# A change to a kernel

A Trainium2 kernel in Tile. Each change is traced through the code before it is run; then its result is given, and at the end why.

## The inputs

From the reference program:

~~~python
D_MODEL = 1024
BATCH = 1
SEQ = 256
DEPTH = 2
EPS = 1e-6
D_FF = 4 * D_MODEL
CONV_CH = D_MODEL // 2
CONV_WIDTH = 31
ATTN_HEAD_DIM = 64
ATTN_HEADS = (D_MODEL // 2) // ATTN_HEAD_DIM
ATTN_WIDTH = ATTN_HEADS * ATTN_HEAD_DIM
MOBA_BLOCK = 256
MOBA_TOP_K = 3
MOBA_Q_CHUNK = 32
AB_IN_WIDTH = 2 * CONV_CH + 3 * ATTN_WIDTH
AB_OUT_WIDTH = CONV_CH + ATTN_WIDTH
LRU_WIDTH = D_MODEL
LRU_HEADS = 8
LRU_BLOCK = LRU_WIDTH // LRU_HEADS
LRU_CONV_WIDTH = 4
LRU_C = 8.0
N_EVEN = (DEPTH + 1) // 2
N_ODD = DEPTH // 2
kernel_name = "hybrid_conformer_moba_rglru_block"
_drawn_inputs = setup_inputs
def setup_inputs(seed: int = 0) -> dict:
    key = jax.random.key(seed)
    ks = iter(jax.random.split(key, 32))
    f32 = jnp.float32
    def nrm(shape, fan_in):
        return jax.random.normal(next(ks), shape, f32) * (fan_in ** -0.5)
    def gain(shape):
        return 1.0 + 0.02 * jax.random.normal(next(ks), shape, f32)
    def bias(shape):
        return 0.01 * jax.random.normal(next(ks), shape, f32)
    x = jax.random.normal(next(ks), (BATCH, SEQ, D_MODEL), f32)
    a_c = jax.random.uniform(next(ks), (N_ODD, LRU_WIDTH), f32, 0.9, 0.999)
    a_base = a_c ** (1.0 / LRU_C)
    lam = jnp.log(a_base) - jnp.log1p(-a_base)
    return {
        "x": x,
        "mix_norm": gain((DEPTH, D_MODEL)),
        "mlp_norm": gain((DEPTH, D_MODEL)),
        "w_up": nrm((DEPTH, D_MODEL, D_FF), D_MODEL),
        "w_down": nrm((DEPTH, D_FF, D_MODEL), D_FF),
        "ab_w_in": nrm((N_EVEN, D_MODEL, AB_IN_WIDTH), D_MODEL),
        "ab_conv_w": nrm((N_EVEN, CONV_WIDTH, CONV_CH), CONV_WIDTH),
        "ab_ln_g": gain((N_EVEN, CONV_CH)),
        "ab_ln_b": bias((N_EVEN, CONV_CH)),
        "ab_w_out": nrm((N_EVEN, AB_OUT_WIDTH, D_MODEL), AB_OUT_WIDTH),
        "c_w_in": nrm((N_ODD, D_MODEL, 2 * LRU_WIDTH), D_MODEL),
        "c_conv_w": nrm((N_ODD, LRU_CONV_WIDTH, LRU_WIDTH), LRU_CONV_WIDTH),
        "c_conv_b": bias((N_ODD, LRU_WIDTH)),
        "c_w_r": nrm((N_ODD, LRU_HEADS, LRU_BLOCK, LRU_BLOCK), LRU_BLOCK),
        "c_b_r": bias((N_ODD, LRU_HEADS, LRU_BLOCK)),
        "c_w_i": nrm((N_ODD, LRU_HEADS, LRU_BLOCK, LRU_BLOCK), LRU_BLOCK),
        "c_b_i": bias((N_ODD, LRU_HEADS, LRU_BLOCK)),
        "c_lambda": lam,
        "c_w_out": nrm((N_ODD, LRU_WIDTH, D_MODEL), LRU_WIDTH),
        "final_norm": gain((D_MODEL,)),
    }
def setup_inputs(seed=0):
    import zlib
    import numpy as np
    out = dict(_drawn_inputs(seed))
    spreads = {}
    factors = {'mix_norm': 2.85,
     'ab_ln_g': 14.1,
     'ab_ln_b': 27.884,
     'c_conv_b': 23.405,
     'c_b_r': 64.0,
     'c_b_i': 81.824,
     'final_norm': 23.476,
     'mlp_norm': 5.207}
    for name, (base, spread) in spreads.items():
        noise = np.random.default_rng([zlib.crc32(name.encode()), seed]).standard_normal(out[name].shape)
        drawn = base * np.exp(spread * noise) if base else spread * noise
        out[name] = __import__('jax').numpy.asarray(drawn.astype(out[name].dtype))
    for name, factor in factors.items():
        out[name] = (out[name] * factor).astype(out[name].dtype)
    return out
~~~

## The kernel

This version passes the check below.

~~~python
from collections import deque
from contextlib import ExitStack
import concourse.bass as bass
import concourse.tile as tile
from concourse import mybir
from concourse._compat import with_exitstack
from concourse.masks import make_identity
F32 = mybir.dt.float32
F32R = mybir.dt.float32r
AF = mybir.ActivationFunctionType
OP = mybir.AluOpType
P = 128
S = 256
D = 1024
KD = D // P
NF = 4096 // P
CONVW = 31
EPS = 1e-6
BIG = 1e30
NRAW = 4
NSPL = 8
LOOK = 3
WARM = (8, 2, 6)
MLP_SHARE = 1
UNIT = 2620
TAP = 396
@with_exitstack
def hybrid_trunk(ctx, tc, x, mix_norm, mlp_norm, w_up, w_down, ab_w_in, ab_conv_w, ab_ln_g, ab_ln_b,
                 ab_w_out, c_w_in, c_conv_w, c_conv_b, c_w_r, c_b_r, c_w_i, c_b_i, c_lambda,
                 c_w_out, final_norm, out):
    nc = tc.nc
    V, A, G, T = nc.vector, nc.scalar, nc.gpsimd, nc.tensor
    consts = ctx.enter_context(tc.tile_pool(name="consts", bufs=1))
    raws = ctx.enter_context(tc.tile_pool(name="raws", bufs=NRAW))
    spl = ctx.enter_context(tc.tile_pool(name="spl", bufs=NSPL))
    act = ctx.enter_context(tc.tile_pool(name="act", bufs=1))
    work = ctx.enter_context(tc.tile_pool(name="work", bufs=2))
    psum = ctx.enter_context(tc.tile_pool(name="psum", bufs=4, space=bass.MemoryType.PSUM))
    ctx.enter_context(tc.manual_schedule(engines={mybir.EngineType.PE,mybir.EngineType.SP}))
    stages = []
    def open_stage(name):
        e = ExitStack()
        stages.append((e, e.enter_context(tc.tile_pool(name=name, bufs=1, reuse_waits="tile"))))
    def close_stage():
        stages.pop()[0].close()
    def st(tag, shape=(P, S), bufs=1):
        return stages[-1][1].tile(list(shape), F32, name=tag, tag=tag, bufs=bufs)
    def bank(tag):
        return psum.tile([P, 512], F32, name="bank" + tag, tag="bank" + tag)
    def wk(tag, shape=(P, S), dt=F32, bufs=2):
        return work.tile(list(shape), dt, name=tag, tag=tag, bufs=bufs)
    open_stage("conv")
    z = st("z", (P, 4, CONVW - 1 + S))
    y = [st(f"y{c}") for c in range(4)]
    ysum = st("ysum")
    gts = [st(f"gt{i}") for i in range(2)]
    open_stage("start")
    pieces, units = [], []
    raw, WH, WL = {}, {}, {}
    at = {"dma": 0, "split": 0}
    share = [0]
    def piece(kind, ap, n):
        pieces.append((kind, ap, n))
        first = len(units)
        for j in range(n):
            units.append((len(pieces) - 1, j))
        return list(range(first, first + n))
    def cols(w, c0, n):
        return piece("k", w.rearrange("(k p) c -> p k c", p=P)[:, :, c0 * P:(c0 + n) * P], n)
    def rows(ap, n=1):
        return piece("r", ap, n)
    def issue(part=None):
        p = at["dma"]
        if p >= len(pieces):
            return
        kind, ap, n = pieces[p]
        a = ap.shape[1]
        lo, hi = part or (0, a)
        if lo == 0:
            raw[p] = raws.tile([P, 2048], F32, name="raw")
        dst = raw[p][:, :n * 1024].rearrange("p (a b) -> p a b", a=a)
        nc.sync.dma_start(dst[:, lo:hi], ap[:, lo:hi])
        if hi == a:
            at["dma"] = p + 1
    def split_next(parts=2):
        u = at["split"]
        at["split"] = u + 1
        p, j = units[u]
        kind, _, n = pieces[p]
        if kind == "k":
            src = raw[p][:, :n * 1024].rearrange("p (k c) -> p k c", k=KD)[:, :, j * P:(j + 1) * P]
        else:
            src = raw[p][:, j * 1024:(j + 1) * 1024].rearrange("p (k c) -> p k c", k=KD)
        wh = spl.tile([P, KD, P], F32R, name="wh")
        wl = spl.tile([P, KD, P], F32R, name="wl")
        st = KD // parts
        for h in range(parts):
            s = slice(h * st, (h + 1) * st)
            A.activation(wh[:, s], src[:, s], AF.Copy)
            eng = G if share[0] > (u * parts + h) % 4 else V
            eng.tensor_tensor(wl[:, s], src[:, s], wh[:, s].bitcast(F32), op=OP.subtract)
        WH[u], WL[u] = wh, wl
        if j == n - 1:
            issue()
    spent = set()
    def ahead(u, parts=2):
        while at["split"] <= min(u, len(units) - 1):
            if at["split"] >= NSPL and at["split"] - NSPL not in spent:
                return
            split_next(parts)
    def weights(u):
        ahead(u)
        assert u in WH, u
        spent.add(u)
        return WH[u], WL[u]
    w_in = ab_w_in[0]
    u_gate, u_val, u_q, u_k, u_o = {}, {}, {}, {}, {}
    wv = w_in.rearrange("(k p) c -> p k c", p=P)[:, :, 2048:2560]
    for c in (0, 1):
        u_gate[c], = cols(w_in, 4 + c, 1)
        u_val[c], = cols(w_in, c, 1)
    u_q[0], u_q[1] = cols(w_in, 8, 2)
    u_k[0], u_k[1] = cols(w_in, 12, 2)
    for c in (2, 3):
        u_gate[c], = cols(w_in, 4 + c, 1)
        u_val[c], = cols(w_in, c, 1)
        if c == 2:
            u_q[c], = cols(w_in, 8 + c, 1)
            u_k[c], = cols(w_in, 12 + c, 1)
    u_v = rows(wv[:, 0:4], 2) + rows(wv[:, 4:8], 2)
    u_q[3], = cols(w_in, 11, 1)
    u_k[3], = cols(w_in, 15, 1)
    wo = ab_w_out[0].rearrange("(k p) c -> p k c", p=P)
    o_order = [4, 5, 6, 7, 0, 1, 2, 3]
    for i in range(0, 8, 2):
        a = o_order[i]
        u_o[a], u_o[a + 1] = rows(wo[:, a:a + 2], 2)
    def mlp_units(layer):
        up, dn = {}, {}
        wd = w_down[layer].rearrange("(f p) c -> p f c", p=P)
        for f in range(0, NF + 4, 2):
            if f < NF:
                up[f], up[f + 1] = cols(w_up[layer], f, 2)
            if f >= 4:
                dn[f - 4], dn[f - 3] = rows(wd[:, f - 4:f - 2], 2)
        return up, dn
    u_up, u_dn = {}, {}
    u_up[0], u_dn[0] = mlp_units(0)
    u_xr, u_gt, u_co = {}, {}, {}
    for c in range(0, 8, 2):
        u_xr[c], u_xr[c + 1] = cols(c_w_in[0], 8 + c, 2)
        if c == 2:
            u_r, = rows(c_w_r[0].rearrange("h i j -> i h j"))
            u_i, = rows(c_w_i[0].rearrange("h i j -> i h j"))
    for c in range(0, 8, 2):
        u_gt[c], u_gt[c + 1] = cols(c_w_in[0], c, 2)
    wco = c_w_out[0].rearrange("(k p) c -> p k c", p=P)
    for i in range(0, 8, 2):
        u_co[i], u_co[i + 1] = rows(wco[:, i:i + 2], 2)
    u_up[1], u_dn[1] = mlp_units(1)
    prologue = ExitStack()
    prologue.enter_context(tc.manual_schedule())
    xrow = st("xrow", (P, 2, D))
    xsrc = x[0].rearrange("(t p) d -> p t d", p=P)
    nc.sync.dma_start(xrow[:, :, 0:512], xsrc[:, :, 0:512])
    mrow = st("mrow", (16, P))
    R = lambda ap: ap.rearrange("a (b p) -> (a b) p", p=P)
    nc.scalar.dma_start(mrow, R(mix_norm))
    issue((0, 4))
    nc.sync.dma_start(xrow[:, :, 512:1024], xsrc[:, :, 512:1024])
    issue((4, 8))
    issue((0, 4))
    issue((4, 8))
    issue()
    issue()
    ones = consts.tile([P, P], F32, name="ones")
    V.memset(ones, 1.0)
    eps_t = consts.tile([P, 1], F32, name="eps")
    V.memset(eps_t, EPS)
    sqrt_warm = consts.tile([P, 1], F32, name="sqrt_warm")
    A.activation(sqrt_warm, eps_t, AF.Sqrt)
    ident = consts.tile([P, P], F32, name="ident")
    make_identity(nc, ident)
    prow = st("prow", (P, P))
    small = [("mlp", R(mlp_norm), 16), ("lng", R(ab_ln_g), 4),
             ("lnb", R(ab_ln_b), 4), ("cw", R(c_conv_w[0]), 32), ("cb", R(c_conv_b), 8),
             ("br", c_b_r[0], 8), ("bi", c_b_i[0], 8), ("lam", R(c_lambda), 8)]
    col0 = {"mix": 0}
    r0 = 16
    G.memset(prow, 0.0)
    wrow = st("wrow", (P, P))
    G.memset(wrow, 0.0)
    nc.sync.dma_start(wrow[:CONVW * 4, :], R(ab_conv_w[0]))
    for name, ap, n in small:
        nc.sync.dma_start(prow[r0:r0 + n, :], ap)
        col0[name] = r0
        r0 += n
    pcol = consts.tile([P, P], F32, name="pcol")
    wcol = consts.tile([P, P], F32, name="wcol")
    def par(name, c):
        i = col0[name] + c
        return pcol[:, i:i + 1]
    def mm3(dst, wpair, k, xpair, first, last):
        wh, wl = wpair
        xh, xl = xpair
        for n, (a, b) in enumerate(((wh, xh), (wh, xl), (wl, xh))):
            T.matmul(dst, lhsT=a[:, k, :], rhs=b, start=first and n == 0, stop=last and n == 2,
                     skip_group_check=True)
    def project(dst, u, xs, order=range(KD)):
        w = weights(u)
        order = list(order)
        for i, k in enumerate(order):
            mm3(dst, w, k, xs[k], i == 0, i == KD - 1)
    def split_act(src, scale, tag, bufs):
        h = wk(tag + "h", dt=F32R, bufs=bufs)
        lo = wk(tag + "l", dt=F32R, bufs=bufs)
        if scale is None:
            A.activation(h, src, AF.Copy)
            V.tensor_tensor(lo, src, h.bitcast(F32), op=OP.subtract)
        else:
            A.activation(h, src, AF.Copy, scale=scale)
            V.scalar_tensor_tensor(lo, src, scale, h.bitcast(F32), op0=OP.mult, op1=OP.subtract)
        return h, lo
    xT = [act.tile([P, S], F32, name=f"xT{k}") for k in range(KD)]
    rstd = act.tile([P, S], F32, name="rstd")
    ssum = act.tile([P, S], F32, name="ssum")
    sumb = act.tile([P, S], F32, name="sumb")
    def residual_chunk(k, acc, gname, g0, xs):
        V.tensor_tensor(xT[k], acc, xT[k], op=OP.add)
        xs[k] = split_act(xT[k], par(gname, g0 + k), "x", KD)
        if k == 0:
            A.activation(ssum, xT[k], AF.Square)
        elif k == KD - 2:
            A.activation(sumb, xT[k], AF.Square)
        else:
            sq = wk("nsq")
            A.activation(sq, xT[k], AF.Square)
            if k < KD - 2:
                G.tensor_tensor(ssum, ssum, sq, op=OP.add)
            else:
                V.tensor_tensor(sumb, sumb, sq, op=OP.add)
    def finish_norm():
        b = bank("b")
        T.matmul(b[:, :S], lhsT=ones, rhs=ssum, start=True, stop=False)
        T.matmul(b[:, :S], lhsT=ones, rhs=sumb, start=False, stop=True)
        A.activation(rstd, b[:, :S], AF.Sqrt, scale=1.0 / D, bias=eps_t)
        V.reciprocal(rstd, rstd)
    bgq = deque()
    def pump(ns):
        while bgq and ns > 0:
            cost, fn = bgq.popleft()
            fn()
            ns -= cost
    warm = bank("b")
    def keep_warm(n):
        for _ in range(n):
            T.matmul(warm[:, :P], lhsT=ones, rhs=ones, start=True, stop=True)
    keep_warm(WARM[0])
    xs = {}
    xb = {}
    T.transpose(warm[:, :16], mrow, ident[:16, :16])
    V.tensor_copy(pcol[:, :16], warm[:, :16])
    def x_transpose(k):
        xb[k] = bank("a")
        for t in range(2):
            T.transpose(xb[k][:, t * P:(t + 1) * P], xrow[:, t, k * P:(k + 1) * P], ident)
        V.tensor_copy(xT[k], xb[k][:, :S])
    share[0] = 4
    for k in range(4):
        x_transpose(k)
        if k:
            xs[k - 1] = split_act(xT[k - 1], par("mix", k - 1), "x", KD)
        if k == 1:
            split_next(4)
    bg0, bv0 = bank("b"), bank("b")
    wg0, wv0 = weights(u_gate[0]), None
    for k in range(4, KD + 4):
        if k < KD:
            x_transpose(k)
        if k <= KD:
            xs[k - 1] = split_act(xT[k - 1], par("mix", k - 1), "x", KD)
        if k == 4:
            split_next(4)
            wv0 = weights(u_val[0])
        mm3(bg0[:, :S], wg0, k - 4, xs[k - 4], k == 4, k == KD + 3)
        if k >= 6:
            mm3(bv0[:, :S], wv0, k - 6, xs[k - 6], k == 6, False)
    for k in range(6, KD):
        mm3(bv0[:, :S], wv0, k, xs[k], False, k == KD - 1)
    ahead(u_gate[1])
    scr = st("scr", (P, D))
    rcol = act.tile([P, 2], F32, name="rcol")
    for t in range(2):
        V.tensor_tensor_reduce(scr, xrow[:, t, :], xrow[:, t, :], 1.0, 0.0, op0=OP.mult, op1=OP.add,
                               accum_out=rcol[:, t:t + 1])
    A.activation(rcol, rcol, AF.Sqrt, scale=1.0 / D, bias=eps_t)
    V.reciprocal(rcol, rcol)
    diag = st("diag", (P, 2, P))
    for t in range(2):
        V.tensor_scalar(diag[:, t], ident, rcol[:, t:t + 1], None, op0=OP.mult)
    G.memset(z[:, :, :CONVW - 1], 0.0)
    def conv_tap(c, j):
        src = z[:, c, j:j + S]
        w = wcol[:, j * 4 + c:j * 4 + c + 1]
        if j == 0:
            V.tensor_scalar(y[c], src, w, None, op0=OP.mult)
        else:
            V.scalar_tensor_tensor(y[c], src, w, y[c], op0=OP.mult, op1=OP.add)
    def slot(u, emit, tail, dve):
        emit()
        ahead(u + LOOK)
        pump(UNIT - dve)
        tail()
    def add_taps(c):
        for j in range(CONVW):
            bgq.append((TAP, lambda c=c, j=j: conv_tap(c, j)))
            if c and j == 8:
                if c == 1:
                    bgq.append((0, lambda: A.activation(ysum, y[0], AF.Copy)))
                else:
                    bgq.append((0, lambda c=c: G.tensor_tensor(ysum, ysum, y[c - 1], op=OP.add)))
    vgb = {0: (bg0, bv0)}
    def gate_unit(c):
        vgb[c] = (bank("b"), bank("b"))
        project(vgb[c][0][:, :S], u_gate[c], xs)
    def gate_tail(c):
        gt = gts[c % 2]
        V.tensor_tensor(gt, vgb[c][0][:, :S], rstd, op=OP.mult)
        A.activation(gt, gt, AF.Sigmoid)
        G.tensor_tensor(gt, gt, rstd, op=OP.mult)
    def val_unit(c):
        project(vgb[c][1][:, :S], u_val[c], xs)
    def val_tail(c):
        V.tensor_tensor(z[:, c, CONVW - 1:], vgb[c][1][:, :S], gts[c % 2], op=OP.mult)
        add_taps(c)
    def first_tail():
        b = bank("a")
        for t in range(2):
            T.matmul(b[:, t * P:(t + 1) * P], lhsT=ones, rhs=diag[:, t], start=t == 0, stop=True,
                     skip_group_check=True)
        T.transpose(b[:, 256:384], wrow, ident)
        T.transpose(b[:, 384:512], prow, ident)
        V.tensor_copy(rstd, b[:, :S])
        V.tensor_copy(wcol, b[:, 256:384])
        V.tensor_copy(pcol[:, 16:], b[:, 400:512])
        gate_tail(0)
        val_tail(0)
        gate_tail(1)
    slot(u_gate[1], lambda: gate_unit(1), first_tail, 2000)
    close_stage()
    open_stage("attention")
    bias = st("bias", (P, 8, 384))
    dist = st("lg", (P, 384), bufs=2)
    G.iota(dist[:, :P], pattern=[[-1, P]], base=0, channel_multiplier=1,
           allow_small_or_imprecise_dtypes=True)
    G.iota(dist[:, P:], pattern=[[-1, 2 * P]], base=P, channel_multiplier=1,
           allow_small_or_imprecise_dtypes=True)
    for lo in (0, 2 * P):
        G.affine_select(dist[:, lo:lo + P], dist[:, lo:lo + P], pattern=[[-1, P]],
                        compare_op=OP.is_ge, fill=BIG, base=0, channel_multiplier=1)
    def make_bias(hs):
        for h in hs:
            A.activation(bias[:, h, :], dist, AF.Copy, scale=2.0 ** -(h + 1))
    vt = st("vt", (P, 2, 512))
    qT = [st(f"qT{c}") for c in range(4)]
    kT = [st(f"kT{c}") for c in range(4)]
    bv2 = []
    def v_unit(i):
        if i == 0:
            bv2.extend((bank("a"), bank("a")))
        wh, wl = (w.rearrange("p (a b) c -> p a (b c)", a=2) for w in weights(u_v[i]))
        for a in range(2):
            k = 2 * i + a
            xh, xl = xs[k]
            for t in range(2):
                s = slice(t * P, (t + 1) * P)
                for n, (p, q) in enumerate(((xh, wh), (xl, wh), (xh, wl))):
                    T.matmul(bv2[t], lhsT=p[:, s], rhs=q[:, a, :], start=k == 0 and n == 0,
                             stop=k == KD - 1 and n == 2)
    def v_tail():
        for t in range(2):
            A.activation(vt[:, t, :], bv2[t], AF.Copy, scale=rcol[:, t:t + 1])
    qkb = {}
    def qk_slot(u, dst, scale, *tails):
        def emit():
            qkb[u] = bank("b")
            project(qkb[u][:, :S], u, xs)
        def tail():
            V.scalar_tensor_tensor(dst, qkb[u][:, :S], scale, rstd, op0=OP.mult, op1=OP.mult)
            for f, h in tails:
                f(h)
        slot(u, emit, tail, 400 + sum(DVE_COST.get(f.__name__, 0) for f, h in tails))
    pT, oB, pr = {}, {}, {}
    def scores(h):
        c, r = divmod(h, 2)
        r = slice(64 * r, 64 * r + 64)
        b = bank("b")
        T.matmul(b[:, :P], lhsT=qT[c][r, :P], rhs=kT[c][r, :P], start=True, stop=True)
        T.matmul(b[:, P:384], lhsT=qT[c][r, P:], rhs=kT[c][r, :], start=False, stop=True,
                 skip_group_check=True)
        lg = st("lg", (P, 384), bufs=2)
        mn = wk("mn", (P, 2), bufs=4)
        den = wk("den", (P, 2), bufs=4)
        for t, s in enumerate((slice(0, P), slice(P, 384))):
            V.tensor_tensor_reduce(lg[:, s], b[:, s], bias[:, h, s], 1.0, 3.0e38, op0=OP.add, op1=OP.min,
                                   accum_out=mn[:, t:t + 1])
        for t, s in enumerate((slice(0, P), slice(P, 384))):
            A.activation(lg[:, s], lg[:, s], AF.Exp, scale=-1.0, bias=mn[:, t:t + 1],
                         accum_out=den[:, t:t + 1])
        V.reciprocal(den, den)
        for t, s in enumerate((slice(0, P), slice(P, 384))):
            A.activation(lg[:, s], lg[:, s], AF.Copy, scale=den[:, t:t + 1])
        pr[h] = lg
    def probs_t(h):
        b = bank("b")
        for i in range(3):
            T.transpose(b[:, i * P:(i + 1) * P], pr[h][:, i * P:(i + 1) * P], ident)
        t = st("pT", (P, 384), bufs=6)
        A.activation(t, b[:, :384], AF.Copy)
        pT[h] = t
    mx = {}
    def pv(h):
        c, r = divmod(h, 2)
        if r == 0:
            oB[c] = bank("b")
        o = oB[c][64 * r:64 * r + 64]
        vs = slice(64 * h, 64 * h + 64)
        T.matmul(o[:, :S], lhsT=vt[:, 0, vs], rhs=pT[h][:, :S], start=True, stop=False)
        T.matmul(o[:, P:S], lhsT=vt[:, 1, vs], rhs=pT[h][:, S:384], start=False, stop=True)
        if r == 1:
            hh = wk("mh", dt=F32R, bufs=KD)
            ll = wk("ml", dt=F32R, bufs=KD)
            of = st("of", bufs=2)
            A.activation(of, oB[c][:, :S], AF.Copy)
            A.activation(hh, of, AF.Copy)
            V.tensor_tensor(ll, of, hh.bitcast(F32), op=OP.subtract)
            mx[4 + c] = (hh, ll)
    def accumulators():
        t = [bank("a") for _ in range(4)]
        return [t[c // 2][:, (c % 2) * S:(c % 2 + 1) * S] for c in range(KD)]
    def out_rows(accs, u, xp, first):
        w = weights(u)
        for c in range(KD):
            for n, (a, b) in enumerate(((w[0], xp[0]), (w[0], xp[1]), (w[1], xp[0]))):
                T.matmul(accs[c], lhsT=a[:, c, :], rhs=b, start=first and n == 0 and c % 2 == 0,
                         stop=False, skip_group_check=True)
    def out_cols(accs, us, xps, done):
        ws = [weights(u) for u in us]
        for c0 in range(0, KD, 2):
            for c in (c0, c0 + 1):
                for i, (w, xp) in enumerate(zip(ws, xps)):
                    for n, (a, b) in enumerate(((w[0], xp[0]), (w[0], xp[1]), (w[1], xp[0]))):
                        T.matmul(accs[c], lhsT=a[:, c, :], rhs=b, start=False,
                                 stop=n == 2 and i == len(us) - 1, skip_group_check=True)
            done(c0)
            done(c0 + 1)
    def next_norm(accs, gname, g0, new):
        def done(c):
            residual_chunk(c, accs[c], gname, g0, new)
        return done
    def ln_mean():
        b = bank("b")
        T.matmul(b[:, :S], lhsT=ones, rhs=ysum, start=True, stop=False)
        T.matmul(b[:, :S], lhsT=ones, rhs=y[3], start=False, stop=True)
        mean = st("mean")
        A.activation(mean, b[:, :S], AF.Copy, scale=1.0 / 512)
        sq = [ysum, wk("nsq"), wk("nsq"), sumb]
        for c in range(4):
            V.tensor_tensor(y[c], y[c], mean, op=OP.subtract)
            A.activation(sq[c], y[c], AF.Square)
            if c == 1:
                G.tensor_tensor(ysum, ysum, sq[c], op=OP.add)
        V.tensor_tensor(sumb, sumb, sq[2], op=OP.add)
    def ln_out():
        b = bank("b")
        T.matmul(b[:, :S], lhsT=ones, rhs=ysum, start=True, stop=False)
        T.matmul(b[:, :S], lhsT=ones, rhs=sumb, start=False, stop=True)
        rs = st("mean")
        A.activation(rs, b[:, :S], AF.Sqrt, scale=1.0 / 512, bias=eps_t)
        V.reciprocal(rs, rs)
        for c in range(4):
            V.tensor_tensor(y[c], y[c], rs, op=OP.mult)
            A.activation(y[c], y[c], AF.Silu, scale=par("lng", c), bias=par("lnb", c))
        for c in range(4):
            mx[c] = split_act(y[c], None, "m", KD)
    DVE_COST = {"scores": 850, "pv": 170}
    SC, PT, PV = scores, probs_t, pv
    slot(u_val[1], lambda: val_unit(1), lambda: (val_tail(1), make_bias((0, 1))), 400)
    qk_slot(u_q[0], qT[0], -0.125, (make_bias, (2, 3)))
    qk_slot(u_q[1], qT[1], -0.125, (make_bias, (4, 5)))
    qk_slot(u_k[0], kT[0], 1.0, (make_bias, (6, 7)))
    qk_slot(u_k[1], kT[1], 1.0, (SC, 0))
    slot(u_gate[2], lambda: gate_unit(2), lambda: (gate_tail(2), scores(1)), 1200)
    slot(u_val[2], lambda: val_unit(2), lambda: (val_tail(2), scores(2), probs_t(0)), 1200)
    qk_slot(u_q[2], qT[2], -0.125, (SC, 3), (PT, 1))
    qk_slot(u_k[2], kT[2], 1.0, (PT, 2))
    slot(u_gate[3], lambda: gate_unit(3), lambda: (gate_tail(3), probs_t(3)), 400)
    slot(u_val[3], lambda: val_unit(3), lambda: (val_tail(3), scores(4)), 1200)
    slot(u_v[0], lambda: v_unit(0), lambda: scores(5), 850)
    slot(u_v[1], lambda: v_unit(1), lambda: probs_t(4), 0)
    slot(u_v[2], lambda: v_unit(2), lambda: probs_t(5), 0)
    slot(u_v[3], lambda: v_unit(3), v_tail, 0)
    qk_slot(u_q[3], qT[3], -0.125, (PV, 0), (PV, 1))
    qk_slot(u_k[3], kT[3], 1.0, (PV, 2), (PV, 3))
    accs = accumulators()
    slot(u_o[4], lambda: out_rows(accs, u_o[4], mx[4], True), lambda: (scores(6), pv(4), pv(5)), 1200)
    slot(u_o[5], lambda: out_rows(accs, u_o[5], mx[5], False), lambda: scores(7), 900)
    slot(u_o[6], lambda: out_rows(accs, u_o[6], mx[6], False), lambda: probs_t(6), 0)
    pump(1e9)
    probs_t(7)
    pv(6)
    ln_mean()
    pv(7)
    ln_out()
    out_rows(accs, u_o[7], mx[7], False)
    prologue.close()
    ahead(u_o[3])
    xs = {}
    out_cols(accs, [u_o[c] for c in range(4)], [mx[c] for c in range(4)], next_norm(accs, "mlp", 0, xs))
    def mlp(layer, xs, last):
        LAG = 3
        TAIL = 3
        hid, held = {}, []
        accs = None
        share[0] = MLP_SHARE
        for f in range(NF + LAG):
            if f < NF:
                b = bank("b")
                project(b[:, :S], u_up[layer][f], xs)
                held.append((f, b))
                if f == 1:
                    finish_norm()
                if f >= 1:
                    for g, b in held:
                        t = wk("relu")
                        V.scalar_tensor_tensor(t, b[:, :S], 0.0, rstd, op0=OP.max, op1=OP.mult)
                        A.activation(t, t, AF.Square)
                        hid[g] = split_act(t, None, "f", LAG + 3)
                    held = []
                ahead(u_up[layer][f] + LOOK)
            d = f - LAG
            if d < 0 or d >= NF - TAIL:
                continue
            if d == 0:
                accs = accumulators()
            u = u_dn[layer][d]
            if last:
                down_rows(accs, u, hid[d], d)
            else:
                out_rows(accs, u, hid[d], d == 0)
            ahead(u + LOOK)
        fs = range(NF - TAIL, NF)
        return accs, [u_dn[layer][f] for f in fs], [hid[f] for f in fs]
    accs, us, hs = mlp(0, xs, False)
    xs = {}
    out_cols(accs, us, hs, next_norm(accs, "mix", KD, xs))
    close_stage()
    close_stage()
    open_stage("layer1")
    spx = st("spx", (P, 3, KD))
    lamc = pcol[:, col0["lam"]:col0["lam"] + KD]
    e, s2, sp = spx[:, 0], spx[:, 1], spx[:, 2]
    A.activation(e, lamc, AF.Abs)
    A.activation(e, e, AF.Exp, scale=-1.0)
    V.tensor_scalar(s2, e, 2.0, None, op0=OP.add)
    V.reciprocal(s2, s2)
    V.tensor_tensor(e, e, s2, op=OP.mult)
    V.tensor_tensor(s2, e, e, op=OP.mult)
    V.memset(sp, 1.0 / 17)
    for n in range(15, 0, -2):
        V.tensor_tensor(sp, sp, s2, op=OP.mult)
        V.tensor_scalar(sp, sp, 1.0 / n, None, op0=OP.add)
    V.tensor_tensor(sp, sp, e, op=OP.mult)
    V.tensor_scalar(e, lamc, -1.0, 0.0, op0=OP.mult, op1=OP.max)
    V.scalar_tensor_tensor(sp, sp, 2.0, e, op0=OP.mult, op1=OP.add)
    V.tensor_scalar(e, sp, -8.0, None, op0=OP.mult)
    V.tensor_scalar(s2, sp, 8.0, None, op0=OP.mult)
    neg8, pos8 = e, s2
    xc, xcs, gi, gr, hseq = {}, {}, {}, {}, {}
    def xr_proj(c):
        b = bank("b")
        project(b[:, :S], u_xr[c], xs)
        ahead(u_xr[c] + LOOK)
        return b
    def xr_chunk(c, b=None):
        b = b or xr_proj(c)
        xp = st("xp", (P, 3 + S), 2)
        G.memset(xp[:, :3], 0.0)
        V.tensor_tensor(xp[:, 3:], b[:, :S], rstd, op=OP.mult)
        t = st(f"xc{c}")
        V.tensor_scalar(t, xp[:, 0:S], par("cw", c), par("cb", c), op0=OP.mult, op1=OP.add)
        for j in range(1, 4):
            V.scalar_tensor_tensor(t, xp[:, j:j + S], par("cw", j * KD + c), t, op0=OP.mult, op1=OP.add)
        xc[c] = t
        xcs[c] = split_act(t, None, "m", KD)
    wri = {}
    def gates(c):
        if not wri:
            for n, u in (("r", u_r), ("i", u_i)):
                wri[n] = weights(u)
        b = bank("b")
        for n, name in enumerate("ri"):
            w = wri[name]
            for m, (p, q) in enumerate(((w[0], xcs[c][0]), (w[0], xcs[c][1]), (w[1], xcs[c][0]))):
                T.matmul(b[:, n * S:(n + 1) * S], lhsT=p[:, c, :], rhs=q, start=n == 0 and m == 0,
                         stop=m == 2, skip_group_check=True)
        r = st("gr", bufs=4)
        i = st("gi", bufs=4)
        A.activation(r, b[:, :S], AF.Sigmoid, bias=par("br", c))
        A.activation(i, b[:, S:], AF.Sigmoid, bias=par("bi", c))
        gr[c], gi[c] = r, i
    def recur_a(c):
        a = st("ga", bufs=4)
        A.activation(a, gr[c], AF.Exp, scale=neg8[:, c:c + 1])
        A.activation(gr[c], gr[c], AF.Tanh, scale=pos8[:, c:c + 1])
        a2 = st("a2", bufs=2)
        G.tensor_tensor(a2, a, a, op=OP.mult)
        V.scalar_tensor_tensor(gr[c], a2, 1.0, gr[c], op0=OP.add, op1=OP.mult)
        G.tensor_tensor(gi[c], gi[c], xc[c], op=OP.mult)
        ga[c] = a
    ga = {}
    def recur_b(c):
        A.activation(gr[c], gr[c], AF.Sqrt)
    def recur_c(c):
        V.tensor_tensor(gi[c], gi[c], gr[c], op=OP.mult)
        V.tensor_tensor_scan(xc[c], ga[c], gi[c], 0.0, op0=OP.mult, op1=OP.add)
    ym = {}
    def gate_chunk(c):
        b = bank("b")
        project(b[:, :S], u_gt[c], xs)
        g = st("gg", bufs=8)
        V.tensor_tensor(g, b[:, :S], rstd, op=OP.mult)
        ym[c] = g
        ahead(u_gt[c] + LOOK)
    def gate_out(c):
        A.activation(ym[c], ym[c], AF.Gelu_apprx_tanh)
        V.tensor_tensor(ym[c], ym[c], xc[c], op=OP.mult)
        mx[c] = split_act(ym[c], None, "m", KD)
    mx = {}
    share[0] = 3
    b0, b1 = xr_proj(0), xr_proj(1)
    finish_norm()
    xr_chunk(0, b0)
    xr_chunk(1, b1)
    xr_chunk(2)
    xr_chunk(3)
    gates(0)
    gates(1)
    xr_chunk(4)
    gates(2)
    gates(3)
    xr_chunk(5)
    for c in range(4):
        recur_a(c)
    for c in range(4):
        recur_b(c)
    xr_chunk(6)
    for c in range(4):
        recur_c(c)
    xr_chunk(7)
    gates(4)
    gates(5)
    gate_chunk(0)
    gates(6)
    gate_chunk(1)
    gates(7)
    for c in range(4, 8):
        recur_a(c)
    for c in range(4, 8):
        recur_b(c)
    gate_chunk(2)
    for c in range(4, 8):
        recur_c(c)
    for c in range(3, 8):
        gate_chunk(c)
        gate_out(c - 3)
    for c in range(5, 8):
        gate_out(c)
    accs = accumulators()
    for c in range(4):
        out_rows(accs, u_co[c], mx[c], c == 0)
        ahead(u_co[c] + LOOK)
    xs = {}
    out_cols(accs, [u_co[c] for c in range(4, 8)], [mx[c] for c in range(4, 8)],
             next_norm(accs, "mlp", KD, xs))
    close_stage()
    open_stage("tail")
    gfin = st("gfin", (P, D))
    G.dma_start(gfin, bass.AP(tensor=final_norm.tensor, offset=final_norm.offset, ap=[[0, P], [1, D]]))
    def down_mm(accs, w, hp, t, half, first, last):
        s = slice(t * P, (t + 1) * P)
        wv3 = [q.rearrange("p (a b) c -> p a (b c)", a=2)[:, half, :] for q in w]
        for n, (p, q) in enumerate(((hp[0], wv3[0]), (hp[1], wv3[0]), (hp[0], wv3[1]))):
            T.matmul(accs[2 * t + half], lhsT=p[:, s], rhs=q, start=first and n == 0,
                     stop=last and n == 2, skip_group_check=True)
    def down_rows(accs8, u, hp, d):
        banks = accs8
        w = weights(u)
        for t in range(2):
            for half in range(2):
                down_mm(banks, w, hp, t, half, d == 0, False)
        if 4 <= d < 20:
            k, t = divmod(d - 4, 2)
            T.matmul(banks[2 * t + k // 4][:, (k % 4) * P:(k % 4 + 1) * P],
                     lhsT=xT[k][:, t * P:(t + 1) * P], rhs=ident, start=False, stop=False,
                     skip_group_check=True)
    acc2 = accumulators
    accumulators = lambda: [bank("a") for _ in range(4)]
    banks, us, hs = mlp(1, xs, True)
    ws = [weights(u) for u in us]
    fcol = st("fcol", (P, 4, 2))
    o_dst = out[0].rearrange("(t p) d -> p t d", p=P)
    for t in range(2):
        xg = st("xg", (P, D), 2)
        for half in range(2):
            for i in range(len(us)):
                down_mm(banks, ws[i], hs[i], t, half, False, i == len(us) - 1)
            bk = banks[2 * t + half]
            hsl = slice(half * 512, (half + 1) * 512)
            sc = st("fsq", (P, 512))
            A.activation(sc, bk, AF.Square, accum_out=fcol[:, half, t:t + 1])
            V.tensor_tensor(xg[:, hsl], bk, gfin[:, hsl], op=OP.mult)
        V.tensor_tensor(fcol[:, 2, t:t + 1], fcol[:, 0, t:t + 1], fcol[:, 1, t:t + 1], op=OP.add)
        A.activation(fcol[:, 2, t:t + 1], fcol[:, 2, t:t + 1], AF.Sqrt, scale=1.0 / D, bias=eps_t)
        V.reciprocal(fcol[:, 3, t:t + 1], fcol[:, 2, t:t + 1])
        A.activation(xg[:, :512], xg[:, :512], AF.Copy, scale=fcol[:, 3, t:t + 1])
        V.tensor_scalar(xg[:, 512:], xg[:, 512:], fcol[:, 3, t:t + 1], None, op0=OP.mult)
        nc.sync.dma_start(o_dst[:, t, :], xg)
    close_stage()
_INS = ['x', 'mix_norm', 'mlp_norm', 'w_up', 'w_down', 'ab_w_in', 'ab_conv_w', 'ab_ln_g', 'ab_ln_b',
        'ab_w_out', 'c_w_in', 'c_conv_w', 'c_conv_b', 'c_w_r', 'c_b_r', 'c_w_i', 'c_b_i', 'c_lambda',
        'c_w_out', 'final_norm']
_OUTS = [((1, 256, 1024), 'float32')]
def kernel(**inputs):
    import numpy as _np
    import concourse.bacc as _bacc
    import concourse.tile as _tile
    from concourse import mybir as _mybir
    from concourse.bass_utils import run_bass_kernel_spmd as _run
    nc = _bacc.Bacc("TRN2", target_bir_lowering=False, num_devices=1)
    arrays, args = {}, []
    for name in _INS:
        a = _np.ascontiguousarray(inputs[name])
        arrays[f"in_{name}_dram"] = a
        args.append(nc.dram_tensor(f"in_{name}_dram", a.shape, _mybir.dt.from_np(a.dtype), kind="ExternalInput").ap())
    for i, (shape, dtype) in enumerate(_OUTS):
        dt = _mybir.dt.from_np(_np.dtype(dtype))
        args.append(nc.dram_tensor(f"out_{i}_dram", shape, dt, kind="ExternalOutput").ap())
    with _tile.TileContext(nc) as tc:
        hybrid_trunk(tc, *args)
    r = _run(nc, [arrays], core_ids=[0])
    got = tuple(r.results[0][f"out_{i}_dram"] for i in range(len(_OUTS)))
    return got[0]
~~~

## The check

Each version is built for the chip and then run in the instruction-level simulator with its race detector on. The run must end, and the outputs must be finite and agree with the reference within bounds. A version can fail by a data race, a semaphore race, a deadlock, NaN or inf, wrong values, a read of memory that it has not written, or a refusal by the build. The simulator fills memory that was never written with NaN and refuses most reads of bytes that still belong to an earlier tile. Tile gives a tile its slot at its first write; tiles of one tag take their slots in the order in which the code first writes them, while other ready work may be reordered; a deadlock over slots is found when the kernel is built.

## Change 1, to the kernel above

~~~diff
--- before.py
+++ after.py
@@ -273,6 +273,7 @@
         if k == 1:
             split_next(4)
     bg0, bv0 = bank("b"), bank("b")
+    share[0] = 4
     wg0, wv0 = weights(u_gate[0]), None
     for k in range(4, KD + 4):
         if k < KD:
@@ -287,7 +288,8 @@
             mm3(bv0[:, :S], wv0, k - 6, xs[k - 6], k == 6, False)
     for k in range(6, KD):
         mm3(bv0[:, :S], wv0, k, xs[k], False, k == KD - 1)
-    ahead(u_gate[1])
+    share[0] = 0
+    ahead(u_val[1])
     scr = st("scr", (P, D))
     rcol = act.tile([P, 2], F32, name="rcol")
     for t in range(2):
@@ -306,9 +308,14 @@
             V.tensor_scalar(y[c], src, w, None, op0=OP.mult)
         else:
             V.scalar_tensor_tensor(y[c], src, w, y[c], op0=OP.mult, op1=OP.add)
+    later = []
     def slot(u, emit, tail, dve):
         emit()
         ahead(u + LOOK)
+        todo = later[:]
+        later.clear()
+        for f in todo:
+            f()
         pump(UNIT - dve)
         tail()
     def add_taps(c):
@@ -327,10 +334,10 @@
         gt = gts[c % 2]
         V.tensor_tensor(gt, vgb[c][0][:, :S], rstd, op=OP.mult)
         A.activation(gt, gt, AF.Sigmoid)
-        G.tensor_tensor(gt, gt, rstd, op=OP.mult)
     def val_unit(c):
         project(vgb[c][1][:, :S], u_val[c], xs)
     def val_tail(c):
+        V.tensor_tensor(gts[c % 2], gts[c % 2], rstd, op=OP.mult)
         V.tensor_tensor(z[:, c, CONVW - 1:], vgb[c][1][:, :S], gts[c % 2], op=OP.mult)
         add_taps(c)
     def first_tail():
@@ -407,10 +414,12 @@
         for t, s in enumerate((slice(0, P), slice(P, 384))):
             A.activation(lg[:, s], lg[:, s], AF.Exp, scale=-1.0, bias=mn[:, t:t + 1],
                          accum_out=den[:, t:t + 1])
-        V.reciprocal(den, den)
-        for t, s in enumerate((slice(0, P), slice(P, 384))):
-            A.activation(lg[:, s], lg[:, s], AF.Copy, scale=den[:, t:t + 1])
         pr[h] = lg
+        def normalise():
+            V.reciprocal(den, den)
+            for t, s in enumerate((slice(0, P), slice(P, 384))):
+                A.activation(lg[:, s], lg[:, s], AF.Copy, scale=den[:, t:t + 1])
+        later.append(normalise)
     def probs_t(h):
         b = bank("b")
         for i in range(3):
@@ -433,7 +442,7 @@
             of = st("of", bufs=2)
             A.activation(of, oB[c][:, :S], AF.Copy)
             A.activation(hh, of, AF.Copy)
-            V.tensor_tensor(ll, of, hh.bitcast(F32), op=OP.subtract)
+            later.append(lambda: V.tensor_tensor(ll, of, hh.bitcast(F32), op=OP.subtract))
             mx[4 + c] = (hh, ll)
     def accumulators():
         t = [bank("a") for _ in range(4)]
@@ -485,34 +494,38 @@
             mx[c] = split_act(y[c], None, "m", KD)
     DVE_COST = {"scores": 850, "pv": 170}
     SC, PT, PV = scores, probs_t, pv
-    slot(u_val[1], lambda: val_unit(1), lambda: (val_tail(1), make_bias((0, 1))), 400)
+    share[0] = 3
+    slot(u_val[1], lambda: val_unit(1), lambda: (val_tail(1), make_bias((0, 1))), 700)
     qk_slot(u_q[0], qT[0], -0.125, (make_bias, (2, 3)))
     qk_slot(u_q[1], qT[1], -0.125, (make_bias, (4, 5)))
+    share[0] = 4
     qk_slot(u_k[0], kT[0], 1.0, (make_bias, (6, 7)))
     qk_slot(u_k[1], kT[1], 1.0, (SC, 0))
     slot(u_gate[2], lambda: gate_unit(2), lambda: (gate_tail(2), scores(1)), 1200)
-    slot(u_val[2], lambda: val_unit(2), lambda: (val_tail(2), scores(2), probs_t(0)), 1200)
+    slot(u_val[2], lambda: val_unit(2), lambda: (val_tail(2), scores(2), probs_t(0)), 1500)
     qk_slot(u_q[2], qT[2], -0.125, (SC, 3), (PT, 1))
     qk_slot(u_k[2], kT[2], 1.0, (PT, 2))
     slot(u_gate[3], lambda: gate_unit(3), lambda: (gate_tail(3), probs_t(3)), 400)
-    slot(u_val[3], lambda: val_unit(3), lambda: (val_tail(3), scores(4)), 1200)
+    slot(u_val[3], lambda: val_unit(3), lambda: (val_tail(3), scores(4)), 1500)
     slot(u_v[0], lambda: v_unit(0), lambda: scores(5), 850)
     slot(u_v[1], lambda: v_unit(1), lambda: probs_t(4), 0)
     slot(u_v[2], lambda: v_unit(2), lambda: probs_t(5), 0)
     slot(u_v[3], lambda: v_unit(3), v_tail, 0)
-    qk_slot(u_q[3], qT[3], -0.125, (PV, 0), (PV, 1))
-    qk_slot(u_k[3], kT[3], 1.0, (PV, 2), (PV, 3))
+    qk_slot(u_q[3], qT[3], -0.125)
+    qk_slot(u_k[3], kT[3], 1.0, (PV, 0), (PV, 1))
     accs = accumulators()
-    slot(u_o[4], lambda: out_rows(accs, u_o[4], mx[4], True), lambda: (scores(6), pv(4), pv(5)), 1200)
-    slot(u_o[5], lambda: out_rows(accs, u_o[5], mx[5], False), lambda: scores(7), 900)
+    slot(u_o[4], lambda: out_rows(accs, u_o[4], mx[4], True), lambda: (scores(6), pv(2), pv(3)), 1200)
+    slot(u_o[5], lambda: out_rows(accs, u_o[5], mx[5], False), lambda: (scores(7), pv(4), pv(5)), 900)
     slot(u_o[6], lambda: out_rows(accs, u_o[6], mx[6], False), lambda: probs_t(6), 0)
     pump(1e9)
     probs_t(7)
     pv(6)
+    pv(7)
+    for f in later:
+        f()
+    out_rows(accs, u_o[7], mx[7], False)
     ln_mean()
-    pv(7)
     ln_out()
-    out_rows(accs, u_o[7], mx[7], False)
     prologue.close()
     ahead(u_o[3])
     xs = {}
~~~

### Trace

1. Hunks in order.
 - `share[0] = 4` before `weights(u_gate[0])`: repeats the value already in force.
 - `share[0] = 0; ahead(u_val[1])` replaces `ahead(u_gate[1])`: one more unit of `wh`/`wl` is split there, with the subtractions on V.
 - A `later` list; `slot` runs its contents after `emit()` and `ahead`, before `pump` and `tail()`.
 - The `gt * rstd` product moves from G in `gate_tail` to V in `val_tail` (buffers `gt0`, `gt1`).
 - `scores`: reciprocal of `den` and the scaling of `lg` are deferred into `later`.
 - `pv`: the write of `ll` (tag `ml`) is deferred into `later`.
 - Schedule: `share` becomes 3 then 4, pump budgets change, and `pv(0)` to `pv(5)` move one slot later.
 - End: `pv(7)`, a flush of `later`, and `out_rows` of `u_o[7]` move ahead of `ln_mean`.

2. Weight splitting. The units are gate0=0, val0=1, gate1=2, val1=3. `ahead(3)` splits units 2 and 3. The guard `at["split"] >= NSPL` does not trigger, because both are below 8. Pieces 0 to 3 were issued by the two half pairs and the two plain `issue()` calls, so `raw[3]` exists. Each split issues one further piece into a raw slot whose reader is that split. V and G both may read SBUF `src` and `wh` and write SBUF `wl`, so the engine choice is legal.

3. Gate product. For c=0, `gate_tail(0)` writes `gt0` as sigmoid, then `val_tail(0)` multiplies it by `rstd` on V and uses it for `z`. `gate_tail(1)` writes `gt1`, and `val_tail(1)` in the next slot multiplies it. For c=2, `gt0` is rewritten by `gate_tail(2)` after its last read in `val_tail(0)`, and `val_tail(2)` follows. Every sigmoid gets exactly one multiplication, and `rstd` is not rewritten until the MLP. The value is unchanged.

4. Is `lg` normalised before it is transposed?
 - `scores(0)` is in the `u_k[1]` tail; its normalise runs in the `u_gate[2]` slot; `probs_t(0)` is in the `u_val[2]` tail.
 - h=1: scores in the `u_gate[2]` tail, normalise in `u_val[2]`, transpose in `u_q[2]`.
 - h=2: `u_val[2]`, `u_q[2]`, `u_k[2]`. h=3: `u_q[2]`, `u_k[2]`, `u_gate[3]`.
 - h=4: `u_val[3]`, `u_v[0]`, `u_v[1]`. h=5: `u_v[0]`, `u_v[1]`, `u_v[2]`.
 - h=6: `u_o[4]`, `u_o[5]`, `u_o[6]`. h=7: `u_o[5]`, `u_o[6]`, then `probs_t(7)` after the pump.
 All eight are in time. The closures bind `lg` and `den` per call, so no late binding mixes heads.

5. Do the two `lg` slots block? `dist` and `lg0` take them, `lg1` takes the slot of `dist`, and `lg2` needs `lg0` free. `scores(2)` is followed by `probs_t(0)`; the transposes need only the normalised `lg0`, which was issued on A one slot earlier. V waits for PE, while PE waits for nothing behind that V write. The same holds for `lg3` against `lg1`, whose normalise ran in `u_val[2]`. No cycle.

6. `pT` has 6 slots. Tiles 0 to 5 fill them. `probs_t(6)` in the `u_o[6]` tail needs tile 0, read by `pv(0)` in the `u_k[3]` tail. `probs_t(7)` needs tile 1, read by `pv(1)` in the same place. Both readers come earlier, so moving `pv` is harmless for this tag.

7. Who writes `ll` before its first reader? In `pv` with r == 1 the code does `later.append(lambda: V.tensor_tensor(ll, of, hh.bitcast(F32), op=OP.subtract))` and `mx[4 + c] = (hh, ll)`. The tile object exists, but no instruction has written it.
 - `qk_slot(u_k[3], kT[3], 1.0, (PV, 0), (PV, 1))`: the tail calls `pv(0)` and `pv(1)`. `later` now holds the write of `mx[4][1]`. That slot has already cleared its own list.
 - `accs = accumulators()` does not flush `later`.
 - `slot(u_o[4], lambda: out_rows(accs, u_o[4], mx[4], True), ...)`: the first statement of `slot` is `emit()`. It runs `out_rows`, whose triple contains `(w[0], xp[1])`, so `T.matmul(accs[c], lhsT=a[:, c, :], rhs=b, ...)` with b = `ll` is emitted for c = 0 to 7. Only after `emit()` and `ahead` does `for f in todo: f()` create the subtraction that writes `ll`.

8. Does anything else put the write first? The prologue's `tc.manual_schedule()` is still open, and dependencies are traced in the order in which the code emits instructions. At the matmul there is no earlier writer of this `ml` tile, so there is no read-after-write edge; the later subtraction would at most wait for the matmuls. `hh` is written by `A.activation(hh, of, AF.Copy)` inside `pv` and is in order. Only the low half is missing.

9. The same shape repeats: `pv(3)` in the `u_o[4]` tail with `mx[5]` read by the `u_o[5]` emit, and `pv(5)` in the `u_o[5]` tail with `mx[6]` read by the `u_o[6]` emit. Three tiles of tag `ml` are read before they are written. For `mx[7]`, `for f in later: f()` runs before `out_rows(accs, u_o[7], mx[7], False)`, so that one is right.

10. Have the `ml` slots been written by an earlier tile? Tag `ml` has `bufs=KD` = 8, and `mx[4]` is its first user; `split_act(..., "m", KD)` comes only in `ln_out`. The bytes under that tile were never written through this tag, and the tile has no slot at the read, since a slot comes at the first write.

11. End hunk. `ln_mean` after `out_rows` of `u_o[7]` uses `bankb`, while the accumulators hold the four `banka` banks. `pump(1e9)` has already finished every tap, so `y[3]` and `ysum` are complete. This closes.

12. Weighing. The `lg` deferral, `gt` product, `pT` slots and weight splits hold. The `ll` deferral does not: the read of `mx[4][1]` precedes its only write on every schedule. The forecast is a refused read of an unwritten tile, first at the `u_o[4]` matmuls. A build refusal over the tile without a slot is a smaller possibility, and NaN from filled memory would be the same fault under another name.

Verdict before the run: it reads memory that it has not written, or goes out of bounds (chance of passing: 3 in 100).

### Result

The version read memory that it had not written, or went out of bounds.

~~~text
RuntimeError: Attempt to read data for sbuf tensor ml_1135 (id: 157) accessed memory that's uninitialized
~~~

## Trying a fix

Step 7 found this fault: `ml_1135` (id 157) carries tag `ml`, the low half that `pv` creates; that it is the tile in `mx[4]` is likely, since step 9 names three. Emitting the write inside `pv` cures all three; `normalise` can stay deferred.

~~~diff
--- before.py
+++ after.py
@@ -443,5 +443,5 @@
             A.activation(of, oB[c][:, :S], AF.Copy)
             A.activation(hh, of, AF.Copy)
-            later.append(lambda: V.tensor_tensor(ll, of, hh.bitcast(F32), op=OP.subtract))
+            V.tensor_tensor(ll, of, hh.bitcast(F32), op=OP.subtract)
             mx[4 + c] = (hh, ll)
     def accumulators():
~~~

Each `ll` is now written in the tail that stores it in `mx`, before the next `emit()` reads it, so all three early reads close. The deferred normalisations still precede their transposes, and the final flush of `later` becomes empty. No tile or slot is added. What remains is a second fault hidden by the first, such as a wait cycle or race from the moved `pv` calls; the order of writes and reads shows none, so a pass is likely. Chance of passing: 93 in 100.

The patched version passed the check.

The run confirms that emitting the subtraction inside `pv` removes the early reads; the patched version was not run on a chip. It cures the fault and adds no wait beyond the read's own need. It gives up the deferral of `ll` and keeps that of `normalise`. "Each `ll` is now written in the tail" is false for `mx[7]`: `pv(7)` runs outside any slot. The now empty final loop over `later` is harmless.

## Why change 1 failed

The rule that decides the case is that a tile's write must be emitted before its first reader, since dependencies follow the order in which the code emits instructions. It comes from that order and from the message. Before the change, `pv` itself emitted the write of `ll`, ahead of the next `emit()`.

A chip would be harmed. The matmuls would take whatever bytes lie there as the low half, because nothing places the subtraction before them. Not run.

The trace in hindsight. Step 7 decided it, and step 9's count holds on recount: `mx[4]`, `mx[5]` and `mx[6]` are read early, while `mx[7]` is flushed in time.

Step 10's "the tile has no slot at the read" did not stop the build: the build finished and the simulator read a placed SBUF tensor. Step 10's claim that the bytes were never written fits the message. Its "comes only in `ln_out`" is false for the whole kernel, since `xr_chunk` and `gate_out` also call `split_act` with tag `m`; they do so after the failing read, so the forecast is not affected. The result also settles step 12's doubts: it was neither a build refusal nor a NaN report.

The checks of the `lg` normalise order, the six `pT` slots and the gate product recount correctly. The patched version keeps those edits and passes.

To carry over. When a write is deferred into a queue of closures, find where the queue is flushed and compare that point with the first emitted read of the same tile, including a read in the next slot's `emit()`.
